# A change to a kernel

A Trainium2 kernel in raw Bass. Each change is traced through the code before it is run; then its result is given, and at the end why.

## The inputs

From the reference program:

~~~python
D_MODEL = 1024
BATCH = 1
SEQ = 256
DEPTH = 2
N_A = DEPTH // 2
N_B = DEPTH - N_A
POOL_WINDOWS = (2, 4, 8, 16)
POOL_GROUP = D_MODEL // len(POOL_WINDOWS)
N_HEADS = 16
HEAD_DIM = 64
N_KV_GROUPS = 4
HEADS_PER_GROUP = N_HEADS // N_KV_GROUPS
CMP_STRIDE = 16
CMP_LEN = 2 * CMP_STRIDE
CMP_HIDDEN = 128
SLC_BLOCK = 64
N_SELECT = 16
WINDOW = 512
Q_BLOCK = 64
N_BRANCH = 3
ROPE_THETA = 500000.0
ROT_DIM = HEAD_DIM // 4
D_FF = 2816
CONV_W = 3
PLE_DIM = 256
EPS = 1e-6
NEG = -1e30
FORCE_SCORE = 1e4
GRID_W = 64
CTX_LEN = 256
N_MOD = 6
SSD_HEADS = 16
SSD_HEAD_DIM = 64
SSD_INNER = SSD_HEADS * SSD_HEAD_DIM
SSD_GROUPS = 4
SSD_STATE = 128
SSD_CONV = 5
SSD_CHUNK = 128
SSD_BC = SSD_GROUPS * SSD_STATE
SSD_CONV_DIM = SSD_INNER + 2 * SSD_BC
SSD_STATE_COLS = SSD_CONV_DIM + 2 * SSD_HEADS
CF_CH = 1024
CF_KERNEL = 31
AB_IN = SSD_INNER + SSD_STATE_COLS + 2 * CF_CH
AB_OUT = SSD_INNER + CF_CH
HG_HEADS = 8
HG_DK = 128
HG_DV = D_MODEL // HG_HEADS
HG_KEY = HG_HEADS * HG_DK
def setup_inputs(seed=0):
    out = dict(first_inputs(seed))
    for name, value in second_inputs(seed + 1).items():
        if name != "x":
            out[name + "_2"] = value
    return out
def setup_inputs(seed=0):
    import zlib
    import numpy as np
    out = dict(_drawn_inputs(seed))
    spreads = {}
    factors = {'cmp_pos_k': 4.206,
     'cf_dw_b_2': 3.074,
     'cf_ln_b_2': 3.688,
     'hg_lb_2': 19.452,
     'norm_kv': 2.987,
     'ssd_conv_b_2': 3.086}
    for name, (base, spread) in spreads.items():
        noise = np.random.default_rng([zlib.crc32(name.encode()), seed]).standard_normal(out[name].shape)
        drawn = base * np.exp(spread * noise) if base else spread * noise
        out[name] = jnp.asarray(drawn.astype(out[name].dtype))
    for name, factor in factors.items():
        out[name] = (out[name] * factor).astype(out[name].dtype)
    return out
~~~

## The kernel

This version passes the check below. Parts that the changes do not touch are left out, as marked.

~~~python
from contextlib import ExitStack, contextmanager
import numpy as np
import concourse.bass as bass
from concourse import mybir
F32 = mybir.dt.float32
F32R = mybir.dt.float32r
BF16 = mybir.dt.bfloat16
I32 = mybir.dt.int32
U32 = mybir.dt.uint32
ALU = mybir.AluOpType
ACT = mybir.ActivationFunctionType
AX = mybir.AxisListType
# ... lines 13 to 15 left out
T = 256
# ... lines 17 to 19 left out
RING = 12
TILES = 8
WINDOWS = (2, 4, 8, 16)
MAXWIN = max(WINDOWS)
HEADS, HD, GROUPS = 16, 64, 4
HPG = HEADS // GROUPS
PAIRED_HEADS = [(2 * j + half) * HPG + r for j in range(GROUPS // 2) for r in range(HPG) for half in range(2)]
ROT = HD // 4
CMP_STRIDE, CMP_LEN = 16, 32
NCMP = T // CMP_STRIDE - 1
# ... lines 30 to 36 stand in the diff
    yield sems
    nc.clear_and_free_semaphores(sems)
    nc.all_engine_barrier(sem_only=True)
class Kit:
    def __init__(self, nc, ctx, weights, n_slots):
        self.nc, self.ctx = nc, ctx
        self.weights, self.n_slots = weights, n_slots
        self.next_slot = 0
        self.ring = self.sb("ring", [P, RING, TILES, P])
        self.ps = ctx.enter_context(nc.psum_tensor("ps", [P, 8, 512], F32))
        self.landed = [ctx.enter_context(nc.semaphore(f"slot_landed{i}")) for i in range(RING)]
# ... lines 48 to 50 left out
        first = self.next_slot
        self.next_slot += n
        return first
    def prefill(self, sp):
        for n in range(RING):
            sp.dma_start(self.ring[:, n], self.weights[n]).then_inc(self.landed[n], 16)
    def refill(self, sp, first, count, used, per=1, mult=1, base=0):
        count = max(0, min(count, self.n_slots - RING - first))
        rounds = count // RING
        def one(s, i):
            n = first + s
            at = n % RING
            sp.wait_ge(used, i * (RING // per * mult) + base + (s // per + 1) * mult)
            sp.dma_start(self.ring[:, at], self.weights[n + RING + i * RING]).then_inc(self.landed[at], 16)
        if rounds > 1:
            with sp.Fori(0, rounds) as i:
                for s in range(RING):
                    one(s, i)
        else:
            rounds = 0
        for s in range(rounds * RING, count):
            one(s, 0)
    def slot(self, pe, n, i=0):
# ... lines 74 to 89 stand in the diff
    squared, summed, rooted, _ = sems
    for t in range(KD):
        act.activation(k.sq[:, t, 0:n], x[:, t, :], ACT.Square).then_inc(squared, 1)
    act.wait_ge(summed, 1)
    act.activation(k.root[:, 0:n], k.ps[:, NORM_BANK, 0:n], ACT.Sqrt, scale=1.0 / D, bias=k.eps[:, 0:1]).then_inc(rooted, 1)
def norm_tensor(k, pe, sems, n):
    squared, summed, _, _ = sems
    for t in range(KD):
        pe.wait_ge(squared, t + 1)
        mm = pe.matmul(k.ps[:, NORM_BANK, 0:n], k.ones[:, :], k.sq[:, t, 0:n], start=(t == 0), stop=(t == KD - 1))
    mm.then_inc(summed, 1)
def norm_vector(k, dve, sems, x, h, gain, n):
    _, _, rooted, normed = sems
    dve.wait_ge(rooted, 1)
    dve.reciprocal(k.rstd[:, 0:n], k.root[:, 0:n])
# ... lines 105 to 108 left out
def constants(k, loads):
# ... lines 110 to 114 left out
    k.root = k.sb("root", [P, T2])
# ... lines 116 to 132 left out
def pool_mixer(k, x, gain, scale, rcount_in):
    nc = k.nc
    first = k.take(2)
    with ExitStack() as local:
# ... lines 137 to 141 left out
        with stage_semaphores(nc, "pool", *NORM_SEMS, "loaded", "u_ready", "mixed") as sems, \
# ... lines 143 to 152 left out
            def _(dve):
# ... lines 154 to 159 left out
                for gi, w in enumerate(WINDOWS):
# ... lines 161 to 167 left out
                    dve.tensor_tensor(u[:, t0:t0 + gt, :], u[:, t0:t0 + gt, :], hp[:, t0:t0 + gt, MAXWIN:],
                                      ALU.subtract).then_inc(u_ready, 1)
# ... lines 170 to 188 left out
    (w_hi, w_lo), (x_hi, x_lo) = w, x
    pe.matmul(out, w_hi, x_hi, start=start, stop=False)
    pe.matmul(out, w_hi, x_lo, start=False, stop=False)
    return pe.matmul(out, w_lo, x_hi, start=False, stop=stop)
def conv_ffn(k, x, gain, taps, name):
    nc = k.nc
    DOWN_PAIRS = KF // 2
    first = k.take(2 * (KF + DOWN_PAIRS))
    YB = 2
    WB = 2
    with ExitStack() as local:
        def sb(nm, shape, dtype=F32):
            return local.enter_context(nc.sbuf_tensor(f"{name}_{nm}", shape, dtype))
        h_hi = sb("h_hi", [P, KD, T], F32R)
        h_lo = sb("h_lo", [P, KD, T], F32R)
        hid = sb("hid", [P, 2, KF, T], F32R)
        y = k.h[:, 0:2 * YB, T:T2].rearrange("p (b h) t -> p b h t", h=2)
        w_hi = sb("w_hi", [P, WB, 2, TILES, P], F32R)
        w_lo = sb("w_lo", [P, WB, 2, TILES, P], F32R)
        with stage_semaphores(nc, name, *NORM_SEMS, "rounded", "h_split", "used", "w_rounded", "w_split", "based", "conved", "gated",
                              "made", "hid_rounded", "hidden", "summed_down") as sems, \
                nc.Block(name=name, no_gpsimd_drain=True) as block:
            norm, (rounded, h_split, used, w_rounded, w_split, based, conved, gated, made, hid_rounded, hidden, down_done) \
                = sems[:4], sems[4:]
            @block.sync
            def _(sp):
                k.refill(sp, first, 2 * (KF + DOWN_PAIRS), w_split, per=2)
            def matmul(pe, out, q, half, t, xt, start, stop):
                w = (w_hi[:, q % WB, half, t, :], w_lo[:, q % WB, half, t, :])
                return product_of_parts(pe, out, w, xt, start, stop)
            @block.tensor
            def _(pe):
# ... lines 221 to 235 stand in the diff
                    for half in range(2):
                        c = 2 * q + half
                        pe.wait_ge(hidden, c + 1 + YB)
                        for m in range(KD):
                            mm = matmul(pe, k.ps[:, m, 0:T], q + KF, half, m, (hid[:, 0, c, :], hid[:, 1, c, :]),
                                        c == 0, c == KF - 1)
                            if c == KF - 1:
                                mm.then_inc(down_done, 1)
                    if q < DOWN_PAIRS - 1:
# ... lines 245 to 310 stand in the diff
def ple(k, x, gain, p_in, name):
    nc = k.nc
    KP = PLE // P
    proj_slots, gate_slots = k.take(2), k.take(KD)
    with ExitStack() as local:
        pt = local.enter_context(nc.sbuf_tensor(f"{name}_p", [P, KP, T], F32))
        proj = local.enter_context(nc.sbuf_tensor(f"{name}_proj", [P, KD, T], F32))
        gate = local.enter_context(nc.sbuf_tensor(f"{name}_gate", [P, 2, T], F32))
        with stage_semaphores(nc, name, *NORM_SEMS, "loaded", "projected", "kept", "product", "gated", "applied") as sems, \
                nc.Block(name=name, no_gpsimd_drain=True) as block:
            norm, (loaded, projected, kept, product, gated, applied) = sems[:4], sems[4:]
# ... lines 322 to 327 left out
            def _(pe):
                pe.wait_ge(loaded, 16)
                for m in range(KD):
                    w = k.slot(pe, proj_slots + m // 4)
# ... lines 332 to 337 left out
                for m in range(KD):
                    if m >= 2:
                        pe.wait_ge(gated, m - 1)
# ... lines 341 to 345 left out
            def _(act):
                norm_scalar(k, act, norm, x, T)
                act.wait_ge(projected, KD)
                for m in range(KD):
                    act.activation(proj[:, m, :], k.ps[:, m // 2, m % 2 * T:(m % 2 + 1) * T], ACT.Copy).then_inc(kept, 1)
                for m in range(KD):
# ... lines 352 to 354 left out
                    act.activation(gate[:, m % 2, :], k.ps[:, 4 + m % 2, 0:T], ACT.Sigmoid).then_inc(gated, 1)
            @block.vector
            def _(dve):
                norm_vector(k, dve, norm, x, k.h[:, :, 0:T], gain, T)
                for m in range(KD):
                    dve.wait_ge(gated, m + 1)
                    dve.wait_ge(kept, m + 1)
# ... lines 362 to 364 left out
def nsa(k, x, gain_kv, gain_q, pos, rope, gate_w_in, cmp_w1_in, cmp_small_in, masks_in, modulated):
    nc = k.nc
    first, o_slots = k.take(20), k.take(KD * (1 + MOD_PER))
# ... lines 368 to 372 left out
    with local:
# ... lines 374 to 377 left out
        with ExitStack() as tmp:
# ... lines 379 to 414 left out
            with stage_semaphores(nc, "nsa", *NORM_SEMS, "loaded", "w1_loaded", "cleared", "q_normed", "used", "angled", "sined",
# ... lines 416 to 620 left out
                def _(act):
# ... lines 622 to 648 left out
                    def exps(m):
# ... lines 650 to 655 left out
                        for qt, to, bank, nk in ((0, s0, S0, P), (1, s1, S1, T)):
                            act.wait_ge(topped, 2 * m + qt + 1)
                            for half in range(2):
                                for br in range(2):
                                    ex = act.activation(to[:, at, half, br, :], k.ps[:, bank + half, br * nk:(br + 1) * nk], ACT.Exp,
                                                        bias=top[:, qt, half, br:br + 1], accum_out=total[:, qt, half, 1 + br:2 + br])
# ... lines 662 to 815 left out
def linear_residual(k, name, first, inp, n, x, x_cols, modulated):
    nc = k.nc
    cond, bias, mods, weights, gains = modulated
# ... lines 819 to 893 left out
def first_block_arrays(a):
# ... lines 895 to 900 left out
    for i in range(2):
# ... lines 902 to 904 left out
        taps = np.concatenate([a["ffn_conv"][i], a["ffn_conv_b"][i][None]], 0)
# ... lines 906 to 946 left out
TT = T2 // P
SH, SP_, SG, SN = 16, 64, 4, 128
SREP = SH // SG
XBC = (SH * SP_ + 2 * SG * SN) // P
XS_TILES = SH * SP_ // P
SCONV, CFK = 5, 31
GRID = 64
ROWS = T // GRID
GH, GC = 8, 64
# ... lines 956 to 959 left out
KE = DEXP // P
# ... lines 961 to 985 left out
        mm = pe.matmul(k.ps[j * MOD_CG:(j + 1) * MOD_CG, bank, :], padded[:, t, :], of[:, at % D:at % D + MOD_RUN],
                       start=(t == 0), stop=(t == KD - 1))
# ... lines 988 to 990 left out
        mm = pe.transpose(k.ps[:, bank, q * P:(q + 1) * P], rows[:, q * P:(q + 1) * P], k.ident[:, :])
    return mm
def mod_keep(k, dve, n, bank, bias, mods, weights, gains):
    layer, third = divmod(n, MOD_BANKS)
    for q in range(MOD_RUN // P):
# ... lines 996 to 998 left out
        last = dve.tensor_tensor(mods[:, layer, tiles, :], of, b, ALU.add)
    for which, scale in ((0, 1), (1, 4)):
        if scale // 2 == third:
# ... lines 1002 to 1005 left out
            last = dve.tensor_tensor(o, o, weights[which][:, layer * KD:(layer + 1) * KD].unsqueeze(2).broadcast_to([P, KD, 2]),
# ... lines 1007 to 1016 left out
def mod_norm_shift(k, act, segs, shift, made, ready, col_major=False):
# ... lines 1018 to 1040 left out
def mod_norm_high(k, act, shift, made, h_hi, rounded, by_column=False):
    for t in range(KD):
        for j in range(SEGS):
            act.wait_ge(made, t * SEGS + j + 1)
            act.activation(segment(h_hi, t, j, by_column), token_order(k, t, j, by_column), ACT.Identity,
                           bias=shift[:, t, j:j + 1]).then_inc(rounded, 1)
def mod_norm_split(k, dve, norm, x, gain, shift, made, rounded, h_hi, h_lo, h_split, by_column=False):
# ... lines 1048 to 1050 left out
    for t in range(KD + 1):
# ... lines 1052 to 1056 left out
        if t:
            for j in range(SEGS):
                dve.wait_ge(rounded, (t - 1) * SEGS + j + 1)
                last = dve.scalar_tensor_tensor(segment(h_lo, t - 1, j, by_column), token_order(k, t - 1, j, by_column),
                                                shift[:, t - 1, j:j + 1], segment(h_hi, t - 1, j, by_column), ALU.add, ALU.subtract)
            last.then_inc(h_split, 1)
def even_in(k, x, col, gain, shift, zs, xbc, dt, cond, padded, mod_bias, mods, weights, gains):
# ... lines 1064 to 1072 left out
    HALF = TILES // 2
# ... lines 1074 to 1078 left out
    with ExitStack() as local:
        def sb(name, shape, dtype=F32):
            return local.enter_context(nc.sbuf_tensor(f"even_{name}", shape, dtype))
        WB = 3
        h_hi = sb("h_hi", [P, KD, T2], F32R)
        h_lo = sb("h_lo", [P, KD, T2], F32R)
        w_hi = sb("w_hi", [P, WB, HALF, P], F32R)
        w_lo = sb("w_lo", [P, WB, HALF, P], F32R)
        raw = sb("dt_raw", [P, 2, TT * 32])
        scaled = (k.root, k.rstd)
        with stage_semaphores(nc, "even_in", *NORM_SEMS, "made", "rounded", "h_split", "used", "w_rounded", "w_split",
# ... lines 1090 to 1101 left out
            def whole(step, after):
# ... lines 1103 to 1162 left out
            def _(act):
                def split(g):
                    if g < 2 * NM:
                        n, half = divmod(g, 2)
                        act.wait_ge(used, g + 1)
                        act.copy(w_hi[:, g % WB].rearrange("p a f -> p (a f)"),
                                 k.slot(act, at_slot[n])[:, half * HALF:(half + 1) * HALF, :].rearrange("p a f -> p (a f)")
                                 ).then_inc(w_rounded, 1)
# ... lines 1171 to 1179 left out
                def scale_taps(n):
                    take_rows(n)
                    at, upto = [max(0, len(shared) * (i - FROM) // (NM - FROM)) for i in (n, n + 1)]
                    for i in range(at, upto):
# ... lines 1184 to 1190 left out
                        if j == CFK // 2:
                            sc = act.activation(cf[:, m, :], u[:, m, :], ACT.Identity, scale=ftaps[:, m, j:j + 1],
                                                bias=ftaps[:, m, CFK:CFK + 1])
# ... lines 1194 to 1222 left out
                for m in range(XBC):
# ... lines 1224 to 1226 left out
                    act.activation(xbc[:, m, :], k.ps[:, n % BANKS, :], ACT.Identity, scale=ctaps[:, m, SCONV // 2:SCONV // 2 + 1],
                                   bias=ctaps[:, m, SCONV:SCONV + 1]).then_inc(based, 1)
# ... lines 1229 to 1253 left out
            def _(dve):
                def split(g):
                    if g < 2 * NM:
                        n, half = divmod(g, 2)
                        dve.wait_ge(w_rounded, g + 1)
                        dve.tensor_tensor(w_lo[:, g % WB], k.ring[:, at_slot[n] % RING, half * HALF:(half + 1) * HALF, :],
                                          w_hi[:, g % WB], ALU.subtract).then_inc(w_split, 1)
# ... lines 1261 to 1294 left out
                def step_logs():
                    dve.wait_ge(dt_product, 1)
                    bias = col("dt_bias").unsqueeze(1).broadcast_to([P, TT, 32])
# ... lines 1298 to 1320 left out
                steps = 8 + XBC
                for n in range(steps):
# ... lines 1323 to 1326 left out
                    else:
                        m, bank = n - 8, (16 + n) % BANKS
                        for j in (0, 1, 3, 4):
                            s = j - SCONV // 2
                            lo, hi = max(0, -s), max(0, s)
                            last = dve.scalar_tensor_tensor(
# ... lines 1333 to 1340 left out
def ssd(k, col, tri, dt, zs, xbc):
# ... lines 1342 to 1348 left out
    with ExitStack() as local:
# ... lines 1350 to 1363 left out
        with stage_semaphores(nc, "ssd_prep", "a_ready", "la_ready", "cleared", "turned", "kept", "summed", "across", "rounded",
                              "ended") as sems, nc.Block(name="ssd_prep", no_gpsimd_drain=True) as block:
            a_ready, la_ready, cleared, turned, kept, summed, across, rounded, ended = sems
# ... lines 1367 to 1450 left out
        with stage_semaphores(nc, "ssd", "rows", "expd", "mixed", "summed", "added", "xdt_made", "xw_made", "faded") as sems, \
# ... lines 1452 to 1456 left out
            def _(pe):
# ... lines 1458 to 1473 left out
                def back(u):
# ... lines 1475 to 1502 left out
            def _(act):
                for u, (s, d, c, g) in enumerate(units):
# ... lines 1505 to 1507 left out
                    for h in range(SREP):
                        ex = act.activation(seg[:, u % 2, h, :], k.ps[:, u % 2, h * P:(h + 1) * P], ACT.Exp,
                                            bias=nacum[:, c, d, g * SREP + h:g * SREP + h + 1])
# ... lines 1511 to 1535 left out
            def _(dve):
                def spread(i):
                    s, d, c, _ = units[i * SG]
                    if i >= 2:
                        dve.wait_ge(summed, (i - 1) * SG)
                    dve.tensor_tensor(heads(xdt[:, i % 2, :]), heads(xs_tok[:, c, :]),
                                      dt4[:, c, d, :].unsqueeze(2).broadcast_to([P, SH, SP_]), ALU.mult).then_inc(xdt_made, 1)
# ... lines 1543 to 1550 left out
                def back(u):
# ... lines 1552 to 1579 left out
def even_out(k, x, col, zs, cf, gate):
    nc = k.nc
    first = k.take(2 * KD)
    gain, ln_g, ln_b = col("ssd_norm_g"), col("ln_g"), col("ln_b")
    part, c_root = zs[:, 0:2, :], zs[:, 2, :]
    HALF, WB, BANKS, NS = TILES // 2, 3, 4, 2 * KD
    Z_BANK, MEAN_BANK, C_BANK = 7, 6, 5
    with ExitStack() as local:
# ... lines 1588 to 1591 left out
        w_hi = sb("w_hi", [P, WB, HALF, P], F32R)
        w_lo = sb("w_lo", [P, WB, HALF, P], F32R)
        with stage_semaphores(nc, "even_out", "w_rounded", "w_split", "used", "z_squared", "z_rounded", "z_split", "z_summed",
# ... lines 1595 to 1640 left out
                def split(g):
                    if g < 2 * NS:
                        n, half = divmod(g, 2)
                        if g >= WB:
                            act.wait_ge(used, g - WB + 1)
                        act.copy(w_hi[:, g % WB].rearrange("p a f -> p (a f)"),
                                 k.slot(act, first + n)[:, half * HALF:(half + 1) * HALF, :].rearrange("p a f -> p (a f)")
                                 ).then_inc(w_rounded, 1)
# ... lines 1649 to 1677 left out
            def _(dve):
                def split(g):
                    if g < 2 * NS:
                        n, half = divmod(g, 2)
                        dve.wait_ge(w_rounded, g + 1)
                        dve.tensor_tensor(w_lo[:, g % WB], k.ring[:, (first + n) % RING, half * HALF:(half + 1) * HALF, :],
                                          w_hi[:, g % WB], ALU.subtract).then_inc(w_split, 1)
# ... lines 1685 to 1687 left out
                def take_product(n):
# ... lines 1689 to 1695 left out
                    for s in range(SEGS):
                        xs = x[:, m, s * T:(s + 1) * T]
                        last = dve.scalar_tensor_tensor(xs, of[:, s * T:(s + 1) * T], gate[:, m, s:s + 1], xs, ALU.mult, ALU.add)
# ... lines 1699 to 1739 left out
    first = k.take(EXPERTS * RING)
# ... lines 1741 to 1770 left out
        with stage_semaphores(nc, f"{name}_route", *NORM_SEMS, "made", "ready", "routed", "scored", "picked", "placed",
                              "turned", "kept", "rows_stored") as sems, nc.Block(name=f"{name}_route", no_gpsimd_drain=True) as block:
# ... lines 1773 to 1879 left out
def moe_experts(k, name, tt_n, first, comb, place, chosen, pick, share, slot_number, tok_number, rows_hbm, y_hbm):
    nc = k.nc
    GU = KD
    with ExitStack() as local:
        def sb(nm, shape, dtype=F32):
            return local.enter_context(nc.sbuf_tensor(f"{name}_{nm}", shape, dtype))
        WB = 4
        w_hi = sb("w_hi", [P, WB, 2, 512], F32R)
        w_lo = sb("w_lo", [P, WB, 2, 512], F32R)
# ... lines 1889 to 1894 left out
        hid = sb("hid", [P, 512])
# ... lines 1896 to 1900 left out
        with stage_semaphores(nc, f"{name}_experts", "tok_made", "selected", "idx_summed", "idx_made", "got_even", "got_odd",
# ... lines 1902 to 1951 left out
            def _(pe):
# ... lines 1953 to 1964 left out
                def slot(e, j, own_parts, bank, is_first, is_last):
                    pe.wait_ge(w_split, step(e, j) + 1)
                    for half in range(2):
                        out = k.ps[:, bank + half, :]
                        wh, wl = w_hi[:, j % WB, half, :], w_lo[:, j % WB, half, :]
                        mm = product_of_parts(pe, out, own_parts, (wh, wl), is_first, is_last)
                    mm.then_inc(used, 1)
# ... lines 1972 to 2013 left out
                def split(e, *steps):
                    for j in steps:
                        act.wait_ge(used, step(e, j) + 1)
                        act.copy(w_hi[:, j % WB].rearrange("p h f -> p (h f)"),
                                 k.slot(act, first + GU + j, e).rearrange("p a f -> p (a f)")).then_inc(w_rounded, 1)
# ... lines 2019 to 2068 left out
                def split(e, *steps):
                    for j in steps:
                        dve.wait_ge(w_rounded, step(e, j) + 1)
                        dve.tensor_tensor(w_lo[:, j % WB].rearrange("p h f -> p (h f)"),
                                          k.ring[:, (first + GU + j) % RING].rearrange("p a f -> p (a f)"),
                                          w_hi[:, j % WB].rearrange("p h f -> p (h f)"), ALU.subtract).then_inc(w_split, 1)
# ... lines 2075 to 2194 left out
def moe_late(k, x, segs, gate, name, n, tt_n, first, late, fullest):
    nc = k.nc
    with ExitStack() as local:
# ... lines 2198 to 2201 left out
        hid = sb("hid", [P, KE, n])
        act_g = sb("act_g", [P, 2, n])
        with stage_semaphores(nc, name, "read", "spread", "diag_made", "product", "gated", "hidden", "down", "added"
                              ) as sems, nc.Block(name=name, no_gpsimd_drain=True) as block:
            read, spread, diag_made, product, gated, hidden, down, added = sems
# ... lines 2207 to 2276 left out
def odd_mixer(k, x, col, gain, shift, gate, hmask, reset):
# ... lines 2278 to 2280 left out
    with outer:
# ... lines 2282 to 2287 left out
        with ExitStack() as local:
# ... lines 2289 to 2291 left out
            NS, F0, G0, O0 = 48, 8, 32, 40
# ... lines 2293 to 2298 left out
            h_hi = tb("hg_h_hi", [P, KD, T2], F32R)
            h_lo = tb("hg_h_lo", [P, KD, T2], F32R)
            w_hi = tb("hg_w_hi", [P, WB, TILES, P], F32R)
            w_lo = tb("hg_w_lo", [P, WB, TILES, P], F32R)
            lb = tb("hg_lbs", [P, 3, GH])
# ... lines 2304 to 2312 left out
            LATE = GH - 2
# ... lines 2314 to 2318 left out
            with stage_semaphores(nc, "odd", *NORM_SEMS, "made", "rounded", "h_split", "used", "w_rounded", "w_split",
                                  "lb1", "lb2", "lb3", "v_made", "v_kept", "taken", "logged", "kx_made", "cum", "expd", "rels",
                                  "turned", "turn_kept", "atts", "att_kept", "states", "chained", "mixed", "kept",
                                  "unit_made", "o_squared", "o_summed", "o_rooted", "o_inverted", "o_spread", "o_normed", "o_rounded", "o_split") as sems, \
                    nc.Block(name="odd", no_gpsimd_drain=True) as block:
                norm, (made, rounded, h_split, used, w_rounded, w_split, lb1, lb2, lb3, v_made, v_kept, taken, logged, kx_made,
                       cum, expd, rels, turned, turn_kept, atts, att_kept, states, chained, mixed, kept,
                       unit_made, o_squared, o_summed, o_rooted, o_inverted, o_spread, o_normed, o_rounded, o_split) = sems[:4], sems[4:]
# ... lines 2327 to 2342 left out
                def _(pool):
                    pool.memset(unit[:, :], 0.0)
                    pool.drain()
                    pool.memset(unit[:, GH - 1:GH], 1.0).then_inc(unit_made, 1)
                @block.tensor
                def _(pe):
# ... lines 2349 to 2362 left out
                    def project(n):
                        pe.wait_ge(w_split, n + 1)
                        if n - F0 < len(PR):
                            pe.wait_ge(v_kept, n - F0 + 1)
                        else:
                            pe.wait_ge(taken, n - F0 - len(PR) + 1)
# ... lines 2369 to 2404 left out
                    def mix(h):
                        pe.wait_ge(att_kept, 2 * h + 2)
                        pe.wait_ge(chained, 2 * h + 2)
                        if h:
                            pe.wait_ge(kept, h)
# ... lines 2410 to 2419 left out
                    def sum_squares(part, first, last):
                        pe.wait_ge(o_squared, part + 1)
                        n = last - first
                        for h in range(first, last):
                            r = h - first
                            mm = pe.matmul(k.ps[0:n, OUT, T:T2], unit[:, GH - 1 - r:GH - 1 - r + n], osq[:, h, :],
                                           start=(r == 0), stop=(r == n - 1))
                        mm.then_inc(o_summed, 1)
                    def spread(h, first, last, part):
                        n = last - first
                        pe.wait_ge(o_inverted, part + 1)
                        at = h % 2 * T
                        pe.matmul(k.ps[:, FACTOR[h], at:at + T], k.ident[0:n, h - first:h - first + 1].broadcast_to([n, P]),
                                  logs[0:n, part, 0:T], start=True, stop=True).then_inc(o_spread, 1)
                    def out_part(m, heads):
                        n = O0 + m
                        pe.wait_ge(w_split, n + 1)
                        for t in heads:
                            pe.wait_ge(o_split, t + 1)
                            mm = product_of_parts(pe, k.ps[:, m, 0:T], (w_hi[:, n % WB, t, :], w_lo[:, n % WB, t, :]),
                                                  (o_hi[:, t, :], o_lo[:, t, :]), t == 0, t == GH - 1)
# ... lines 2441 to 2446 stand in the diff
                            turn_ends(h - 2, 0)
# ... lines 2448 to 2457 stand in the diff
                        for n in places[1]:
                            project(n)
                        if live(h - 2):
# ... lines 2461 to 2472 stand in the diff
                    pe.wait_ge(taken, G0 - F0 + GH)
                    for m in range(WB):
                        out_part(m, range(LATE))
                    for t in range(LATE, GH):
                        spread(t, LATE, GH, 1)
                    for m in range(WB):
                        out_part(m, range(LATE, GH)).then_inc(used, 1)
                    for m in range(WB, KD):
                        out_part(m, range(GH)).then_inc(used, 1)
                @block.scalar
                def _(act):
                    def split(n):
                        if n < NS:
                            act.wait_ge(used, n + 1)
                            act.copy(w_hi[:, n % WB], k.slot(act, in_slots + n)).then_inc(w_rounded, 1)
# ... lines 2488 to 2491 left out
                    mod_norm_high(k, act, shift, made, h_hi, rounded, by_column=True)
                    act.wait_ge(lb1, 1)
                    act.activation(lb[:, 0:2, :], lb[:, 0:2, :], ACT.Exp).then_inc(lb2, 1)
                    for n in range(F0):
                        split(n + WB)
                    act.wait_ge(h_split, KD)
                    for i in range(8):
                        if i < 7:
                            act.wait_ge(v_made, i + 1)
                        else:
                            act.wait_ge(used, F0 + WB)
                        act.copy(v[:, i // 2, i % 2 * 512:(i % 2 + 1) * 512], k.ps[:, i, :]).then_inc(v_kept, 1)
# ... lines 2504 to 2507 left out
                    def exps(h, d):
# ... lines 2509 to 2516 left out
                        act.activation(rel[:, d, KM:KB + 1, :], rin[:, d, 1:3, :], ACT.Exp, scale=-1.0).then_inc(expd, 1)
                    def root(part, n):
                        act.wait_ge(o_summed, part + 1)
                        act.activation(logs[0:n, part, 0:T], k.ps[0:n, OUT, T:T2], ACT.Sqrt, scale=1.0 / P, bias=k.eps[0:n, 0:1]
                                       ).then_inc(o_rooted, 1)
                    def take(n):
                        act.wait_ge(used, n + 1 + WB)
                        of = k.ps[:, PR[(n - F0) % 3], :]
                        if n >= G0:
                            act.activation(sg[:, n - G0, :], of[:, 0:T], ACT.Silu).then_inc(taken, 1)
                            return
                        h, d = (n - F0) // 3, (n - F0) % 3 - 1
                        if d < 0:
                            act.activation(q[:, h, :], of[:, 0:T], ACT.Silu).then_inc(taken, 1)
# ... lines 2531 to 2533 left out
                        act.activation(kx[:, h % 2, d, :], of, ACT.Sigmoid).then_inc(taken, 1)
                    def logs_of(h):
                        act.drain()
                        for d in range(2):
                            if h:
                                act.wait_ge(cum, 2 * h + d - 1)
                            act.activation(logs[:, d, :], kx[:, h % 2, d, :], ACT.Ln, scale=lb[:, 1, h:h + 1], bias=lb[:, 0, h:h + 1]
                                           ).then_inc(logged, 1)
                        act.drain()
                        for d in range(2):
                            act.activation(kx[:, h % 2, d, :], kx[:, h % 2, d, :], ACT.Identity, scale=lb[:, 2, h:h + 1],
                                           bias=lb[:, 1, h:h + 1]).then_inc(kx_made, 1)
                    for h in range(ROUNDS):
                        places = tiles(h)
                        if live(h - 3):
                            act.wait_ge(mixed, h - 2)
                            if h - 3 == GH - 1:
                                act.activation(osq[:, h - 3, :], k.ps[:, OUT, 0:T], ACT.Square).then_inc(o_squared, 1)
                            act.activation(o[:, h - 3, :], k.ps[:, OUT, 0:T], ACT.Copy).then_inc(kept, 1)
                        if live(h - 2):
                            keep_turned(h - 2, 0)
                        if h == GH + 1:
                            act.wait_ge(rels, 2 * GH)
                            act.activation(osq[:, 0:LATE, :], o[:, 0:LATE, :], ACT.Square).then_inc(o_squared, 1)
                        if live(h - 1):
                            exps(h - 1, 0)
                        for n in places[0]:
                            split(n + WB)
                        if live(h - 2):
# ... lines 2563 to 2575 stand in the diff
                        if live(h):
# ... lines 2577 to 2587 stand in the diff
                @block.vector
                def _(dve):
                    def split(n):
                        if n < NS:
                            dve.wait_ge(w_rounded, n + 1)
                            dve.tensor_tensor(w_lo[:, n % WB], k.ring[:, (in_slots + n) % RING], w_hi[:, n % WB], ALU.subtract
                                              ).then_inc(w_split, 1)
                    dve.tensor_tensor(lb[:, 2, :], lb_in[:, 0:GH], lb_in[:, GH:], ALU.max)
                    dve.drain()
                    for i in range(2):
                        lw = dve.tensor_tensor(lb[:, i, :], lb_in[:, i * GH:(i + 1) * GH], lb[:, 2, :], ALU.subtract)
# ... lines 2599 to 2601 left out
                    mod_norm_split(k, dve, norm, x, gain, shift, made, rounded, h_hi, h_lo, h_split, by_column=True)
# ... lines 2603 to 2605 left out
                    dve.tensor_tensor(lb[:, 2, :], lb[:, 0, :], lb[:, 1, :], ALU.add)
                    dve.drain()
                    dve.reciprocal(lb[:, 2, :], lb[:, 2, :])
                    dve.drain()
                    dve.tensor_tensor(lb[:, 0, :], lb[:, 1, :], lb[:, 2, :], ALU.mult)
                    dve.drain()
                    dve.tensor_scalar(lb[:, 1, :], lb[:, 0, :], -1.0, 1.0, ALU.mult, ALU.add)
                    dve.drain()
                    dve.tensor_scalar(lb[:, 2, :], lb[:, 1, :], -1.0, None, ALU.mult).then_inc(lb3, 1)
# ... lines 2615 to 2677 left out
                    def invert(part, n):
                        dve.wait_ge(o_rooted, part + 1)
                        dve.reciprocal(logs[0:n, part, 0:T], logs[0:n, part, 0:T]).then_inc(o_inverted, 1)
                    def gate_out(first, last):
                        dve.wait_ge(taken, G0 - F0 + last)
                        dve.wait_ge(o_squared, 1 + first // LATE)
                        dve.wait_ge(kept, last)
                        dve.tensor_tensor(o[:, first:last, :], o[:, first:last, :], sg[:, first:last, :], ALU.mult)
# ... lines 2686 to 2690 left out
                    def split_out(t):
                        dve.wait_ge(o_rounded, t + 1)
                        dve.tensor_tensor(o_lo[:, t, :], o[:, t, :], o_hi[:, t, :], ALU.subtract).then_inc(o_split, 1)
                    for h in range(ROUNDS):
# ... lines 2695 to 2702 left out
                            split(n + WB)
                        if live(h - 1):
                            weigh(h - 1, 0)
                        for n in places[1]:
                            split(n + WB)
                        if live(h - 2):
                            mask(h - 2, 1)
                            chain(h - 2, 1)
# ... lines 2711 to 2719 stand in the diff
                        norm_out(t)
                        if t:
                            split_out(t - 1)
                    gate_out(LATE, GH)
                    invert(1, GH - LATE)
                    dve.drain()
                    for t in range(4, LATE):
                        norm_out(t)
                        split_out(t - 1)
                    split_out(LATE - 1)
                    for t in range(LATE, GH):
                        norm_out(t)
                    for t in range(LATE, GH):
# ... lines 2733 to 2773 left out
def second_block_cols(a, cl, at):
# ... lines 2775 to 2777 left out
    def spread(row):
        return np.broadcast_to(np.asarray(row).reshape(1, -1), (P, np.asarray(row).size))
# ... lines 2780 to 2785 left out
    taps = np.concatenate([a["ssd_conv_w_2"][0], a["ssd_conv_b_2"]], 0)
    put("ssd_taps", taps.reshape(SCONV + 1, XBC, P).transpose(2, 1, 0).reshape(P, -1))
    taps = np.concatenate([a["cf_dw_w_2"][0], a["cf_dw_b_2"]], 0)
# ... lines 2789 to 2803 left out
    half = i // (GC // 2)
# ... lines 2805 to 2810 left out
def second_block(k, x, col, tri, hmask, reset, slot_number, tok_number, modulated, stop=None):
    hbm = (k.nc.dram_tensor("token_rows", [T2, D], F32).ap(), k.nc.dram_tensor("expert_rows", [EXPERTS * P, D], F32).ap())
    k.upto = tri[:, 0, :]
    cond, bias, mods, weights, gains = modulated
# ... lines 2815 to 2833 left out
def build_program(nc, ins, out, n_slots, col_at):
    with ExitStack() as ctx:
        k = Kit(nc, ctx, ins["weights"], n_slots)
        stored = ctx.enter_context(nc.semaphore("stored"))
        both = k.sb("both", [P, KD, T2])
# ... lines 2839 to 2850 left out
        def taps(i):
# ... lines 2852 to 2873 left out
    first, parts, at = first_block_arrays(a)
# ... lines 2875 to 2898 left out
~~~

## The check

Each version is built for the chip and then run in the instruction-level simulator with its race detector on. The run must end, and the outputs must be finite and agree with the reference within bounds. A version can fail by a data race, a semaphore race, a deadlock, NaN or inf, wrong values, a read of memory that it has not written, or a refusal by the build. The simulator fills memory that was never written with NaN and refuses most reads of bytes that still belong to an earlier tile. The race detector takes semaphore waits and drains, with what follows from them, as order. Queue order serves between TensorE's matmuls and transposes, except in the row-tile case below; on another engine it does not order a compute instruction's write after an earlier compute instruction's read, whatever the distance. It also counts as data races, when nothing orders them, two engines on one PSUM bank and 32-partition quadrant, reads included; two matmuls from different row tiles of one tiling mode into one bank and quadrant; and two Pool instructions in which different Q7 cores both read or both write the same 16 partitions, the cores being counted from each operand's start partition. A wait on an engine's compute instruction covers its earlier compute instructions. Most reads of SBUF or PSUM bytes last written under another tensor's name are refused, padding included.

## Change 1, to the kernel above

~~~diff
--- before.py
+++ after.py
@@ -30,7 +30,6 @@
 DFF = 2816
 KF = DFF // P
 PLE = 256
-PAIRS_PER_ROUND = RING // 2
 @contextmanager
 def stage_semaphores(nc, stage, *names):
     sems = [nc.alloc_semaphore(f"{stage}_{n}") for n in names]
@@ -74,16 +73,6 @@
         at = n % RING
         pe.wait_ge(self.landed[at], 16 * (n // RING + 1) + i * 16)
         return self.ring[:, at]
-def rounds_then_rest(engine, steps, per_round, body):
-    whole = steps // per_round
-    if whole > 1:
-        with engine.Fori(0, whole) as i:
-            for j in range(per_round):
-                body(i * per_round + j, j, i)
-    else:
-        whole = 0
-    for n in range(whole * per_round, steps):
-        body(n, n, 0)
 NORM_SEMS = ("squared", "summed", "rooted", "normed")
 NORM_BANK = 7
 def norm_scalar(k, act, sems, x, n):
@@ -221,15 +210,16 @@
                 pe.sem_inc(used, WB)
                 norm_tensor(k, pe, norm, T)
                 pe.wait_ge(h_split, KD)
-                def pair(p, j, i):
+                def pair(p):
                     pe.wait_ge(conved, p + 1)
                     pe.wait_ge(w_split, p + 1)
                     for half in range(2):
                         for t in range(KD):
-                            mm = matmul(pe, k.ps[:, j % 2, half * T:(half + 1) * T], j, half, t, (h_hi[:, t, :], h_lo[:, t, :]),
+                            mm = matmul(pe, k.ps[:, p % 2, half * T:(half + 1) * T], p, half, t, (h_hi[:, t, :], h_lo[:, t, :]),
                                         t == 0, t == KD - 1)
                     mm.then_inc(used, 1)
-                rounds_then_rest(pe, KF, PAIRS_PER_ROUND, pair)
+                for p in range(KF):
+                    pair(p)
                 pe.wait_ge(conved, KF + YB)
                 for q in range(DOWN_PAIRS):
                     pe.wait_ge(w_split, KF + q + 1)
@@ -245,66 +235,68 @@
                         mm.then_inc(used, 1)
             @block.scalar
             def _(act):
-                def split(q, j, i, ring_rounds):
+                def split(q):
                     act.wait_ge(used, q + 1)
                     for half in range(2):
-                        w = k.slot(act, first + 2 * j + half, ring_rounds)
-                        act.copy(w_hi[:, j % WB, half], w).then_inc(w_rounded, 1)
-                split(0, 0, 0, 0)
+                        w = k.slot(act, first + 2 * q + half)
+                        act.copy(w_hi[:, q % WB, half], w).then_inc(w_rounded, 1)
+                split(0)
                 norm_scalar(k, act, norm, x, T)
-                split(1, 1, 0, 0)
+                split(1)
                 for t in range(KD):
                     act.wait_ge(norm[3], t + 1)
                     act.copy(h_hi[:, t, :], k.h[:, t, 0:T]).then_inc(rounded, 1)
-                def pair(p, j, i):
+                def pair(p):
                     act.wait_ge(used, p + 1 + WB)
                     act.wait_ge(hidden, p + 1)
                     for half in range(2):
-                        act.activation(y[:, j % YB, half], k.ps[:, j % 2, half * T:(half + 1) * T], ACT.Identity,
-                                       scale=taps[:, bass.ds(p + half * KF, 1), 2], bias=taps[:, bass.ds(p + half * KF, 1), 3]
+                        act.activation(y[:, p % YB, half], k.ps[:, p % 2, half * T:(half + 1) * T], ACT.Identity,
+                                       scale=taps[:, slice(p + half * KF, p + half * KF + 1), 2], bias=taps[:, slice(p + half * KF, p + half * KF + 1), 3]
                                        ).then_inc(based, 1)
-                    split(p + WB, j + WB, i, i)
+                    split(p + WB)
                     act.wait_ge(conved, p + 1 + YB)
-                    act.activation(y[:, j % YB, 1], y[:, j % YB, 1], ACT.Silu).then_inc(gated, 1)
+                    act.activation(y[:, p % YB, 1], y[:, p % YB, 1], ACT.Silu).then_inc(gated, 1)
                     act.wait_ge(made, p + 1)
-                    act.copy(hid[:, 0, p], y[:, j % YB, 0]).then_inc(hid_rounded, 1)
-                rounds_then_rest(act, KF, PAIRS_PER_ROUND, pair)
+                    act.copy(hid[:, 0, p], y[:, p % YB, 0]).then_inc(hid_rounded, 1)
+                for p in range(KF):
+                    pair(p)
                 for q in range(KF + WB, KF + DOWN_PAIRS):
-                    split(q, q, 0, 0)
+                    split(q)
             @block.vector
             def _(dve):
-                def split(q, j, i, ring_rounds):
+                def split(q):
                     for half in range(2):
                         dve.wait_ge(w_rounded, 2 * q + half + 1)
-                        tt = dve.tensor_tensor(w_lo[:, j % WB, half], k.ring[:, (first + 2 * j + half) % RING], w_hi[:, j % WB, half],
+                        tt = dve.tensor_tensor(w_lo[:, q % WB, half], k.ring[:, (first + 2 * q + half) % RING], w_hi[:, q % WB, half],
                                                ALU.subtract)
                     tt.then_inc(w_split, 1)
-                split(0, 0, 0, 0)
+                split(0)
                 norm_vector(k, dve, norm, x, k.h[:, :, 0:T], gain, T)
                 dve.sem_inc(conved, YB)
                 dve.sem_inc(hidden, YB)
                 for t in range(KD):
                     dve.wait_ge(rounded, t + 1)
                     dve.tensor_tensor(h_lo[:, t, :], k.h[:, t, 0:T], h_hi[:, t, :], ALU.subtract).then_inc(h_split, 1)
-                split(1, 1, 0, 0)
-                def pair(p, j, i):
+                split(1)
+                def pair(p):
                     dve.wait_ge(based, 2 * p + 2)
                     for back in (1, 2):
                         for half in range(2):
                             st = dve.scalar_tensor_tensor(
-                                y[:, j % YB, half, back:], k.ps[:, j % 2, half * T:(half + 1) * T - back],
-                                taps[:, bass.ds(p + half * KF, 1), 2 - back], y[:, j % YB, half, back:], ALU.mult, ALU.add)
+                                y[:, p % YB, half, back:], k.ps[:, p % 2, half * T:(half + 1) * T - back],
+                                taps[:, slice(p + half * KF, p + half * KF + 1), 2 - back], y[:, p % YB, half, back:], ALU.mult, ALU.add)
                         if back == 1:
                             dve.drain()
                     st.then_inc(conved, 1)
-                    split(p + WB, j + WB, i, i)
+                    split(p + WB)
                     dve.wait_ge(gated, p + 1)
-                    dve.tensor_tensor(y[:, j % YB, 0], y[:, j % YB, 0], y[:, j % YB, 1], ALU.mult).then_inc(made, 1)
+                    dve.tensor_tensor(y[:, p % YB, 0], y[:, p % YB, 0], y[:, p % YB, 1], ALU.mult).then_inc(made, 1)
                     dve.wait_ge(hid_rounded, p + 1)
-                    dve.tensor_tensor(hid[:, 1, p], y[:, j % YB, 0], hid[:, 0, p], ALU.subtract).then_inc(hidden, 1)
-                rounds_then_rest(dve, KF, PAIRS_PER_ROUND, pair)
+                    dve.tensor_tensor(hid[:, 1, p], y[:, p % YB, 0], hid[:, 0, p], ALU.subtract).then_inc(hidden, 1)
+                for p in range(KF):
+                    pair(p)
                 for q in range(KF + WB, KF + DOWN_PAIRS):
-                    split(q, q, 0, 0)
+                    split(q)
                 for m in range(KD):
                     dve.wait_ge(down_done, m + 1)
                     dve.tensor_tensor(x[:, m, :], k.ps[:, m, 0:T], x[:, m, :], ALU.add)
@@ -2441,6 +2433,8 @@
                         return mm
                     for h in range(ROUNDS):
                         places = tiles(h)
+                        if h - 3 == GH - 1:
+                            pe.wait_ge(o_rooted, 1)
                         if live(h - 3):
                             mix(h - 3)
                         if live(h - 2):
@@ -2448,10 +2442,6 @@
                             attend(h - 2, 0)
                         for n in places[0]:
                             project(n)
-                        if h == GH + 1:
-                            pe.wait_ge(unit_made, 1)
-                            pe.wait_ge(kept, LATE + 1)
-                            sum_squares(0, 0, LATE)
                         if live(h - 2):
                             carry(h - 2, 0)
                             turn_ends(h - 2, 1)
@@ -2461,12 +2451,13 @@
                             attend(h - 2, 1)
                             carry(h - 2, 1)
                         if h == GH + 1:
-                            pe.wait_ge(taken, G0 - F0 + GH - 2)
-                            for t in range(4):
-                                spread(t, 0, LATE, 0)
+                            pe.wait_ge(unit_made, 1)
+                            pe.wait_ge(kept, LATE + 1)
+                            sum_squares(0, 0, LATE)
                         for n in places[2]:
                             project(n)
-                    for t in range(4, LATE):
+                    pe.wait_ge(taken, G0 - F0 + GH - 2)
+                    for t in range(LATE):
                         spread(t, 0, LATE, 0)
                     pe.wait_ge(kept, GH)
                     sum_squares(1, LATE, GH)
@@ -2563,13 +2554,13 @@
                             keep_turned(h - 2, 1)
                         if live(h - 1):
                             exps(h - 1, 1)
-                        if h == GH + 1:
-                            root(0, LATE)
                         for n in places[0]:
                             take(n)
                         for n in places[1]:
                             split(n + WB)
                             take(n)
+                        if h == GH + 1:
+                            root(0, LATE)
                         for n in places[2]:
                             take(n)
                             split(n + WB)
@@ -2577,11 +2568,13 @@
                             logs_of(h)
                         if h == GH + 1:
                             act.activation(osq[:, LATE, :], o[:, LATE, :], ACT.Square)
+                            act.activation(lb[:, 0, :], lb[:, 1, :], ACT.Sqrt)
                     def round_out(t):
                         act.wait_ge(o_normed, t + 1)
                         act.copy(o_hi[:, t, :], o[:, t, :]).then_inc(o_rounded, 1)
+                    round_out(0)
                     root(1, GH - LATE)
-                    for t in range(GH):
+                    for t in range(1, GH):
                         round_out(t)
                     for n in range(O0 + WB, NS):
                         split(n)
@@ -2711,9 +2704,8 @@
                         if live(h - 1):
                             weigh(h - 1, 1)
                         if h == GH + 1:
+                            gate_out(0, LATE)
                             invert(0, LATE)
-                            gate_out(0, LATE)
-                            dve.drain()
                         for n in places[2]:
                             split(n + WB)
                     for t in range(4):
~~~

### Trace

1. The diff, in order.
   - Hunks 1 and 2 delete `PAIRS_PER_ROUND` and `rounds_then_rest`.
   - The `conv_ffn` hunks unroll the pair loop on PE, ACT and DVE. `j` and `i` become `p`, and `bass.ds` becomes `slice`.
   - In the `odd_mixer` PE stream, `wait_ge(o_rooted, 1)` is added ahead of `mix(7)`. `sum_squares(0, 0, LATE)` moves behind `carry(h - 2, 1)`. All spreads of part 0 now stand behind the round loop, with `wait_ge(taken, G0 - F0 + GH - 2)`.
   - In the ACT stream, `root(0, LATE)` moves behind the takes of `places[1]`. A Sqrt from `lb[:, 1]` into `lb[:, 0]` is added. `round_out(0)` moves ahead of `root(1)`.
   - In the DVE stream, `gate_out(0, LATE)` now precedes `invert(0, LATE)`, and the following `dve.drain()` is gone.

2. `conv_ffn` indices. KF is 22. The old whole count was 22 // 6 = 3, covering p = 0..17, then 18..21 with j = n. For p = 7 the old form had j = 1, i = 1, so bank 1, `y` slot 1 and taps column 7. The new form gives 7 % 2 = 1 everywhere. A round of 6 is even, so every parity agrees, and p = 21 matches too.

3. Ring slots. The old `split(p + WB, j + WB, i, i)` at p = 7 used n = first + 6 with 16 added to the wait. The new form uses n = first + 18, which is 12 further: the same ring index, and `n // RING` is one larger, so the wait value is equal. The last call inside pairs is `split(23)`. The tail covers 24..32, and 33 steps in all equal KF + DOWN_PAIRS. SP still refills against `w_split` with `per=2`.

4. Operand legality of `taps[:, slice(c, c + 1), 2]`: it gives [P, 1], as `bass.ds(c, 1)` did. At p = 21, half 1, the column is 43 of 44. Other users of `rounds_then_rest`, if any, would stand in lines left out; none is printed.

5. Can round 9 deadlock? LATE is 6, from `LATE = GH - 2`. PE now runs `mix(6)`, the head-7 work, `project` for `places[0]` and `places[1]`, then `sum_squares(0)`. That last waits `unit_made` 1, `kept` 7 and `o_squared` 1. ACT raises `kept` to 7 at the top of round 9 and `o_squared` right after `keep_turned(7, 0)`, both ahead of `root(0)`. ACT takes `places[0]` and `places[1]` before root; those need only projections that PE issues before `sum_squares`. The chain is open.

6. DVE in round 9: `gate_out(0, 6)` waits `taken` 30, `o_squared` 1 and `kept` 6. The old DVE stream also needed 30 there, before its `places[2]` splits, which feed later projections. So tiles through 37 are taken in `places[0]` and `places[1]` or earlier, and ACT now does that before root. `invert(0)` then waits `o_rooted` 1, which needs `o_summed` 1. PE reaches it after head-7 work whose DVE parts (`mask`, `chain`) stand earlier in the DVE stream. No cycle.

7. Is bank OUT safe? `sum_squares(0)` writes `k.ps[0:6, OUT, T:T2]` after `kept` 7, so the ACT copy out of OUT has ended. `root(0)` reads that half on ACT. The next PE write to OUT is `mix(7)` in round 10. The old spreads, waiting on `o_inverted`, used to order it; the new `wait_ge(o_rooted, 1)` does now. `sum_squares(1)` waits `kept` 8 and comes later still. Closed by that line.

8. Do the late spreads collide? FACTOR's values are left out. In the old order, spreads 0..3 preceded the `places[2]` projections and `mix(7)`, with no wait on `norm_out` between. Had their banks been among those written by this later work, its writes would have met the DVE reads, so they are apart from OUT and from the PR bank of tile 39. Tile 37 lies in PR[2], since 29 % 3 = 2, and the wait for `taken` 30 is kept before the spreads. Spreads 4 and 5 already stood after the loop. `project(39)` loses that cover, but its own wait is 39 - 8 - 3 + 1 = 29, and tile 36 is the previous user of PR[1].

9. The removed DVE drain: what orders `gate_out`'s write of `o[:, 0:6]` before `norm_out(t)`? The Trainium skill warns that the Vector engine's own pipeline flush does not make a same-engine read-after-write safe. Now `invert` comes after `gate_out` and carries `o_inverted`. PE's `spread` waits for it and increments `o_spread`. `norm_out`'s lines are left out, but it takes the factor that `spread` places in PSUM, so it must follow `o_spread`. A wait on `invert` covers the earlier `gate_out`, so the order is DVE to PE to DVE. The second use, `gate_out(LATE, GH)`, keeps its drain.

10. The new Sqrt: who writes and reads `lb`? It reads `lb[:, 1, :]`, all eight columns written by DVE ahead of `lb3`. It overwrites `lb[:, 0, :]`, which `logs_of` reads as the Ln bias. ACT queue order does not order a write after a read. However, `logs_of(7)` has `act.drain()` after its two Ln instructions, before the Identity pair, and round 9 is later. No printed line reads `lb[:, 0]` afterwards. Shapes are [P, 8] on both sides in SBUF.

11. Can that Sqrt give NaN? `lb[:, 1]` is 1 minus e1 / (e0 + e1), with the maximum subtracted before Exp. With e1 = 1 and e0 near 0 the quotient is at most 1, so the operand is at least 0. Even with strongly scaled `hg_lb_2` it reaches 0, and the root of 0 is finite. The result is not consumed by any printed line.

12. `round_out(0)` before `root(1)`: it waits `o_normed` 1, which needs `spread(0)`. PE issues all six spreads before `sum_squares(1)`, so PE does not wait for `root(1)` first. DVE's `split_out(1)` needs `o_rounded` 2; ACT reaches it after `root(1)`, which needs `o_summed` 2, and that needs only `kept` 8 and `o_squared` 2 from round 10. Progress holds.

13. Does `round_out(0)` write bytes still read? It formerly followed `o_summed` 2. If `o_hi` lay over `h_hi`, ACT's `take(39)` already waits for every projection. If it lay over `osq`, tile 0 is read only by `sum_squares(0)`, finished before `o_rooted` 1, while `sum_squares(1)` reads tiles 6 and 7. The allocation itself is left out.

14. `out_part` writes banks 0 upward after `o_split` 1. DVE's `norm_out` and `split_out` order is unchanged, and all part-0 spreads still precede every `out_part` on PE.

15. Weighing: no certain fault appears. The riskiest new access is `norm_out` reading `o` without the drain, closed by `o_inverted` on an `invert` issued after `gate_out`. Next is `mix(7)` in OUT, closed by `wait_ge(o_rooted, 1)`. Residual doubt lies in the hidden FACTOR and aliasing lines, where a data race would be the likeliest form. The forecast is a pass.

Verdict before the run: it passes the check (chance of passing: 86 in 100).

### Result

The version passed the check. It also gave the right result on a Trainium2 chip.

## Why change 1 passed

A near version failed with a data race:

~~~text
PsumBankConflict: PSUM bank conflict (core 0): PE WRITE(ps) and the earlier Activation READ(ps) both use PSUM bank 7, partitions 0-31, and nothing orders them: the earlier instruction is Activation instruction #1635 and engine PE is only synchronized with Activation instructions through #1633.
Prior Instruction I-19366 : ACT Activation wait:S[odd_o_summed]>=1 out=[dt.float32@hg_logs_set:[[1024, 6], [1, 256]]] in=[dt.float32@ps_set+3840:[[4096, 6], [1, 256]], dt.float32@eps_set:[[1, 6], [1, 1]], 0.0078125, 0] func=ActivationFunctionType.Sqrt  update:S[odd_o_rooted]++1
[cut]
~~~

From that version to this one:

~~~diff
--- before.py
+++ after.py
@@ -2434,4 +2434,6 @@
                     for h in range(ROUNDS):
                         places = tiles(h)
+                        if h - 3 == GH - 1:
+                            pe.wait_ge(o_rooted, 1)
                         if live(h - 3):
                             mix(h - 3)
~~~

The easiest place to break was PSUM bank OUT at the top of round 10. `root(0, LATE)` on ACT reads `k.ps[0:n, OUT, T:T2]`, and `mix(7)` on PE then writes OUT. Before the change, PE issued `spread(t, 0, LATE, 0)` inside round 9. Its wait on `o_inverted`, which `invert` raises only after `o_rooted`, placed the Sqrt read before `mix(7)`. The change puts every part-0 spread behind the round loop, so that cover goes. The waits inside `mix(7)` (`att_kept` 16, `chained` 16, `kept` 7) do not stand in for it.

The line that keeps it right is `pe.wait_ge(o_rooted, 1)` under `if h - 3 == GH - 1:`. The near version differs by that line alone. Its message names the Sqrt that updates `odd_o_rooted`, reading offset 3840 = 7 × 512 + 256, which is bank 7, columns T onward. PE was synchronized with Activation only through #1633, and the read is #1635. The PE write is unnamed in the part shown, but it must be `mix(7)`: the added wait stands directly ahead of it, and `sum_squares(1)` waits for `kept` 8, which ACT raises only after `root(0, LATE)`.

The deciding rule comes from the check and the message, and the PSUM page agrees: two engines on one bank and quadrant need an order even at disjoint columns.

The trace in hindsight. The forecast was right. Step 7 decided it: it names `mix(7)`, the lost cover of the old spreads and the new `wait_ge(o_rooted, 1)`, which the near version's message confirms. 

Steps 8, 9 and 13 rested on left-out lines: FACTOR's banks, the body of `norm_out`, and the allocation of `o_hi`. The pass settles for the checker that no race or refused read arises from these. The chip run gave the right result, though it does not prove each order by itself. Steps 5, 6 and 12 on progress are borne out, since the run ended.

To carry over. When waiting matmuls are moved later on the PE queue, list which PSUM reads their waits also covered. Then check that the next PE write to each such bank, other columns included, still waits for the reader.
